# A change to a kernel

A Trainium2 kernel in raw Bass. Each change is traced through the code before it is run; then its result is given, and at the end why.

## The inputs

From the reference program:

~~~python
D_MODEL = 1024
BATCH = 1
SEQ = 256
DEPTH = 2
CHUNK = 64
N_A_LAYERS = DEPTH // 2
N_B_LAYERS = DEPTH - N_A_LAYERS
HEAD_DIM = 64
MIX_WIDTH = D_MODEL
MEM_HEADS = 4
MEM_WIDTH = MEM_HEADS * HEAD_DIM
MIXER_WIDTH = MIX_WIDTH - MEM_WIDTH
POOL_WINDOWS = (2, 4, 8, 16)
POOL_GROUPS = len(POOL_WINDOWS)
POOL_GROUP_WIDTH = MIXER_WIDTH // POOL_GROUPS
ATTN_HEADS = MIXER_WIDTH // HEAD_DIM
KV_HEADS = 4
GQA_GROUP = ATTN_HEADS // KV_HEADS
WINDOW = 128
WINDOW_CHUNKS = WINDOW // CHUNK
ROT_DIM = HEAD_DIM // 4
ROPE_THETA = 500000.0
D_FF = ((8 * D_MODEL // 3 + 127) // 128) * 128
N_MEM = 256
EPS = 1e-6
NEG_INF = -1e30
kernel_name = 'hybrid_pool_swa_sink_yoco_encoder'
_drawn_inputs = setup_inputs
def setup_inputs(seed: int = 0) -> dict:
    key = jax.random.key(seed)
    ks = jax.random.split(key, 26)
    def nrm(k, shape, fan_in):
        return jax.random.normal(k, shape, jnp.float32) * (fan_in ** -0.5)
    def gain(k, shape):
        return 1.0 + 0.05 * jax.random.normal(k, shape, jnp.float32)
    start = jax.random.randint(ks[2], (BATCH, 1), 0, 4096, dtype=jnp.int32) * CHUNK
    positions = (start + jnp.arange(SEQ, dtype=jnp.int32)[None, :]).astype(jnp.int32)
    return {
        'x': jax.random.normal(ks[0], (BATCH, SEQ, D_MODEL), jnp.float32),
        'mem': jax.random.normal(ks[1], (BATCH, N_MEM, D_MODEL), jnp.float32),
        'positions': positions,
        'ffn1_norm': gain(ks[3], (DEPTH, D_MODEL)),
        'ffn1_w_gate_up': nrm(ks[4], (DEPTH, D_MODEL, 2 * D_FF), D_MODEL),
        'ffn1_w_down': nrm(ks[5], (DEPTH, D_FF, D_MODEL), D_FF),
        'mix_norm': gain(ks[6], (DEPTH, D_MODEL)),
        'w_in': nrm(ks[7], (DEPTH, D_MODEL, MIX_WIDTH), D_MODEL),
        'w_out': nrm(ks[8], (DEPTH, MIX_WIDTH, D_MODEL), MIX_WIDTH),
        'pool_w': nrm(ks[9], (N_A_LAYERS, POOL_GROUPS, POOL_GROUP_WIDTH, POOL_GROUP_WIDTH), POOL_GROUP_WIDTH),
        'pool_scale': gain(ks[10], (N_A_LAYERS, MIXER_WIDTH)),
        'attn_q_norm': gain(ks[11], (N_B_LAYERS, HEAD_DIM)),
        'attn_sinks': 0.5 * jax.random.normal(ks[12], (N_B_LAYERS, ATTN_HEADS), jnp.float32),
        'kv_norm': gain(ks[13], (D_MODEL,)),
        'w_kv': nrm(ks[14], (D_MODEL, 2 * KV_HEADS * HEAD_DIM), D_MODEL),
        'k_norm': gain(ks[15], (HEAD_DIM,)),
        'mem_norm': gain(ks[16], (DEPTH, D_MODEL)),
        'w_mem_kv': nrm(ks[17], (DEPTH, D_MODEL, 2 * MEM_WIDTH), D_MODEL),
        'mem_q_norm': gain(ks[18], (DEPTH, HEAD_DIM)),
        'mem_k_norm': gain(ks[19], (DEPTH, HEAD_DIM)),
        'ffn2_norm': gain(ks[20], (DEPTH, D_MODEL)),
        'ffn2_w_gate_up': nrm(ks[21], (DEPTH, D_MODEL, 2 * D_FF), D_MODEL),
        'ffn2_w_down': nrm(ks[22], (DEPTH, D_FF, D_MODEL), D_FF),
    }
def setup_inputs(seed=0):
    import zlib
    import numpy as np
    out = dict(_drawn_inputs(seed))
    spreads = {}
    factors = {'attn_q_norm': 8.0,
     'attn_sinks': 8.0,
     'kv_norm': 7.912,
     'k_norm': 8.0,
     'mem_norm': 8.0,
     'mem_q_norm': 8.0,
     'mem_k_norm': 8.0}
    for name, (base, spread) in spreads.items():
        noise = np.random.default_rng([zlib.crc32(name.encode()), seed]).standard_normal(out[name].shape)
        drawn = base * np.exp(spread * noise) if base else spread * noise
        out[name] = __import__('jax').numpy.asarray(drawn.astype(out[name].dtype))
    for name, factor in factors.items():
        out[name] = (out[name] * factor).astype(out[name].dtype)
    return out
~~~

## The kernel

This version passes the check below. Parts that the changes do not touch are left out, as marked.

~~~python
from contextlib import ExitStack
import numpy as np
import concourse.bass as bass
from concourse import mybir
F32 = mybir.dt.float32
F32R = mybir.dt.float32r
I32 = mybir.dt.int32
ALU = mybir.AluOpType
ACT = mybir.ActivationFunctionType
AX = mybir.AxisListType
P = 128
D = 1024
S = 256
# ... lines 14 to 17 left out
STEPS = FF // FB
HD = 64
MIXER = 768
NHA = MIXER // HD
KVH = 4
GQA = NHA // KVH
MEMH = 4
GROUPS = 4
GW = MIXER // GROUPS
GC = GW // 2
WINDOWS = (2, 4, 8, 16)
CHUNK = 64
# ... lines 30 to 50 left out
def weight_slots():
    used = [0] * SLOTS
    base = 0
# ... lines 54 to 82 left out
GAIN_ROWS = [("ffn1_norm", 0, 2), ("mem_norm", 2, 2), ("mix_norm", 4, 2), ("ffn2_norm", 6, 2), ("kv_norm", 8, 1)]
GAINS = 9
FIRST_GAINS = 2
# ... lines 86 to 92 stand in the diff
STEP_OF = {"H0": 0, "H2": 1, "H3": 2, "H45": 3, "H7": 4, "H8": 5}
HEADNORMS = ["mk0", "mq0", "k1", "mk1", "qa1", "qm1"]
HEADSUMS = ["mk0", "mq0", "k1", ("qa1", 0), ("qa1", 1), "mk1", ("qm1", 0), ("qm1", 1)]
# ... lines 96 to 98 left out
QUERY_BANK = (6, 7, 1, 3)
ROUNDS = [("mem", 0, 0, MEMH, 2 * P), ("mem", 1, 0, MEMH, 2 * P),
# ... lines 101 to 108 stand in the diff
          ("Y1", 0, 0): 0, ("Y1", 0, 1): 3, ("Y1", 1, 0): 2, ("Y1", 1, 1): 7}
SMALL_LOADS = 28
BLOCK = 32
BLOCKS = P // BLOCK
EARLY = max(WINDOWS)
POOL_CHUNKS = MIXER // P
# ... lines 115 to 119 left out
SOFT = 1024
def shape_constants():
    ident = np.eye(P, dtype=np.float32)
    t = np.arange(S)
    band = np.zeros((S, GROUPS, S), np.float32)
# ... lines 125 to 130 left out
    early = 1.0 / np.minimum(np.arange(EARLY) + 1, np.array(WINDOWS)[group][:, :, None])
# ... lines 132 to 140 left out
def encoder_kernel(nc, a, out):
    with ExitStack() as ctx:
        def sb(name, shape, dt=F32):
            return ctx.enter_context(nc.sbuf_tensor(name, shape, dt))
        def sem(name):
            return ctx.enter_context(nc.semaphore(name))
        ps = ctx.enter_context(nc.psum_tensor("ps", [P, 8, 512], F32))
# ... lines 148 to 152 left out
        ycat = sb("ycat", [P, NT, D])
# ... lines 154 to 156 left out
        both = sb("mainT", [P, KC, 2, S], F32R)
# ... lines 158 to 170 left out
        kv_sb = sb("kv_sb", [P, NT, 512])
        mkv_sb = sb("mkv_sb", [P, NT, 512])
# ... lines 173 to 183 left out
        pT = sb("pT", [P, 2, SOFT])
# ... lines 185 to 191 left out
        v_mixed = sb("v_mixed", [P, KVH * HD])
# ... lines 193 to 212 left out
        den = sb("den", [P, 2, 8])
# ... lines 214 to 240 left out
        turned = [[sem(f"turned{t}{b}") for b in range(2)] for t in range(NT)]
# ... lines 242 to 276 left out
        qT_ready = sem("qT_ready")
# ... lines 278 to 285 left out
        probs_scaled = sem("probs_scaled")
        score_done = sem("score_done")
        max_ready = sem("max_ready")
        probs_ready = sem("probs_ready")
        probs_turned = sem("probs_turned")
# ... lines 291 to 297 stand in the diff
        pool_step = sem("pool_step")
        out_landed = sem("out_landed")
        def all_used(eng, unit):
            s, c = unit
            eng.wait_ge(weights_used[s], c * 2 + 2)
        def product_done(eng, t, first_done, count, unit):
            if t == 0:
                eng.wait_ge(first_done, count)
            else:
                all_used(eng, unit)
        SUM_STAGES = ["ffn0", "out0", "ffn1", "ffn2", "out1", "ffn3"]
        SUM_BASE = [0, 3, 5, 8, 11, 13]
        def sum_of(eng, r, t, b):
            name = SUM_STAGES[r]
            if name.startswith("ffn"):
                if (t, b) == (1, 1):
                    all_used(eng, UNIT[name, "end"])
                else:
                    eng.wait_ge(sum_done, SUM_BASE[r] + 2 * t + b + 1)
            elif t == 0:
                eng.wait_ge(sum_done, SUM_BASE[r] + b + 1)
            else:
                all_used(eng, column_units(name, b)[1])
        def half(w, b):
# ... lines 322 to 330 stand in the diff
            return slice(2 * part, 2 * part + 2)
        def first_turned_view(t, part):
            k = 2 * part
            return ps[:, FIRST_BANKS[t][part], k * P:(k + 2) * P].rearrange("p (k t) -> p k t", k=2)
        def first_gain(k):
            g = SPLIT_GAIN["H0"] * KC + k
# ... lines 337 to 355 left out
        def turned_view(name, t, b):
            if name == "M":
                return mem_turned[b][:, :, t * P:(t + 1) * P]
            return ps[:, turn_bank(name, t, b), :].rearrange("p (k t) -> p k t", k=4)
        def slots(r):
            kind, t, h0, nh, width = ROUNDS[r]
            return [(w * (nh // 2) + q, w, q, 2 * q + w) for w in range(2) for q in range(nh // 2)]
        def score_view(r):
            kind, t, h0, nh, width = ROUNDS[r]
            bank = ROUND_BANK[r]
            return ps[:, bank:bank + 2, 0:nh // 2 * width].rearrange("p w (q k) -> p w q k", k=width)
        def scale_view(r):
            kind, t, h0, nh, width = ROUNDS[r]
# ... lines 369 to 372 left out
            first = 8 * t + (4 if kind == "mem" else 0)
            return head_rs[:, HEADNORMS.index("qm1"), first:first + 4]
        def scaled_by(r):
            kind, t, h0, nh, width = ROUNDS[r]
            if r < LAYER_ROUNDS[0][1]:
                return head_no("mq0")
            return head_no(("qa1" if (kind, h0) == ("band", 0) else "qm1", t))
# ... lines 380 to 382 left out
            return x.rearrange("p (w q) -> p w q", w=2)
        def probs_view(r):
# ... lines 385 to 396 stand in the diff
            return ps[:, ROUND_BANK[t], 0:2 * P].rearrange("p (k t) -> p k t", k=2)
        def z_bank(l, t, n):
# ... lines 399 to 402 left out
        def _(sp):
# ... lines 404 to 410 left out
            def load(unit, b, parts, turn=0):
                s, c = unit
                if not isinstance(turn, int) or c + turn > 0:
                    sp.wait_ge(lo_ready[s], (c + turn) * 2 + (b - 1))
# ... lines 415 to 423 left out
            def load_down(name, i, unit=None, halves=(0, 1)):
                turn = i if unit is None else 0
# ... lines 426 to 463 left out
            for name, n in STAGES:
                if n == 0:
                    load_gate_up(name, 1, (1, 0) if name == "ffn0" else (0, 1))
                    if name == "ffn0":
                        sp.dma_start(ycat[:, :, :], a["mem"][0].rearrange("(t p) d -> p t d", p=P)).then_inc(mem_landed, 16)
# ... lines 469 to 490 left out
        def _(pool):
# ... lines 492 to 575 left out
            pool.wait_ge(head_ready, HEADREADY.index("k1") + 1)
# ... lines 577 to 592 left out
        def _(act):
            def high(stage, unit, j, halves=(0, 1), turn=0):
                s, c = unit
                landings = 32 if s == UNIT["ffn0", 1][0] else 0
                for b in halves:
                    act.wait_ge(raw_landed[s][b], (c + turn) * 32 + landings)
                    if not isinstance(turn, int) or c + turn > 0:
                        act.wait_ge(weights_used[s], (c + turn) * 2 + (b - 1))
# ... lines 601 to 612 left out
            def turned_copy(r):
                kind, t, h0, nh, width = ROUNDS[r]
                act.wait_ge(o_done, 2 * (r - 1))
                part = nh * width // 2
                for b in range(2):
                    act.wait_ge(probs_turned, 2 * r + b + 1)
                    nc.scalar.copy(pT[:, r % 2, b * part:(b + 1) * part],
                                   ps[:, ROUND_BANK[r] + b, 0:part]).then_inc(pT_by_act, 1)
            def high_unit(name, m, halves=(0, 1)):
                high(name, UNIT[name, m], unit_part(name, m)[1], halves)
# ... lines 623 to 638 left out
            def split(name, t, b):
                if name in SCALES:
                    act.wait_ge(scaled[t][b], scale_no(name, t, b))
                    src = scaled_view(t, b)
# ... lines 643 to 653 stand in the diff
            def parts(f, c, fb):
                if fb == 0:
                    act.wait_ge(gu_done, f * STEPS + c + 1)
                elif isinstance(c, int) and (f, c) == (0, 0):
# ... lines 658 to 681 left out
                    first_x_hi[0] if part == 0 else split_hi[0][0], 1)
            def split_gained(part):
# ... lines 684 to 690 stand in the diff
                                               scale=first_gain(k))
                ins.then_inc(first_x_hi[1] if part == 0 else split_hi[1][0], 1)
            def ffn(f, norm, after, behind=None):
# ... lines 694 to 696 left out
                def first_step():
                    if f == 0:
                        parts(f, 0, 0)
                        high(name, gate[1], 1, (1,), turn=1)
# ... lines 701 to 733 left out
                last = STEPS - 1
# ... lines 735 to 752 left out
                act.wait_ge(act_ready, (e0 + last) * 2 + 2)
# ... lines 754 to 776 left out
            def query_copy(n, t):
# ... lines 778 to 786 left out
                ins.then_inc(qT_ready, 1)
# ... lines 788 to 802 left out
            def query_squares(n, t):
                i = QUERIES.index((n, t))
                act.wait_ge(z_ready, 2 * NT + i + 1)
                before = ("qa1", 0) if i == 1 else "mk1" if i == 2 else ("qm1", 0)
                if i > 0:
                    act.wait_ge(head_summed, head_no(before))
                nc.scalar.activation(head_scratch, query_view(n, t), ACT.Square).then_inc(q_squared, 1)
            def memory_high(t):
                act.wait_ge(o_done, 2 * (t + 1))
# ... lines 812 to 819 left out
            def exponentials(r):
                kind, t, h0, nh, width = ROUNDS[r]
# ... lines 822 to 829 stand in the diff
                    ins = nc.scalar.activation(probs_view(r)[:, n, :], score_view(r)[:, w, q, :], ACT.Exp,
                                               bias=neg_max[:, r % 2, n:n + 1], scale=scale_view(r)[:, head:head + 1],
                                               accum_out=den[:, r % 2, n:n + 1])
                    if q == nh // 2 - 1:
                        ins.then_inc(probs_ready, 1)
# ... lines 835 to 860 left out
            def pool_split_out(name, after):
                high_unit(name, 0)
                split(after, 0, 0)
                high_unit(name, 1)
                split(after, 1, 0)
                row_sum(after, 0)
                split(after, 0, 1)
# ... lines 868 to 875 stand in the diff
                high_unit(name, 1)
                row_sum(after, 0)
                row_sum(after, 1)
                split(after, 1, 1)
            ffn(0, "H0", "H2")
            high_unit("z0b", 0)
            high_unit("z0b", 1)
            high_unit("z0a", 0)
# ... lines 884 to 894 left out
            for i, (left, right) in enumerate(POOL_BANKS):
                act.wait_ge(pooled_done, i + 1)
                if left == right:
                    for c, rows in enumerate((slice(0, HD), slice(HD, P))):
                        nc.scalar.copy(pooledT[left][rows, :],
                                       ps[rows, SUM_BANK + i, c * S:(c + 1) * S]).then_inc(pooled_ready, 1)
# ... lines 901 to 919 left out
            for t in range(NT):
                product_done(act, t, kv_done, 1, UNIT["kv", 1])
                act.wait_ge(row_scaled, row_scaled_no("H45", t))
                nc.scalar.activation(kv_sb[:, t, :], ps[:, KV_BANK + t, :], ACT.Copy,
                                     scale=row_scale("H45", t)).then_inc(kv_ready, 1)
# ... lines 925 to 934 left out
            high_unit("z1b", 0)
# ... lines 936 to 938 left out
            high_unit("z1b", 1)
            exponentials(3)
# ... lines 941 to 947 stand in the diff
            z_copy(1, 1, 1)
            split("Y1", 0, 0)
            query_squares(1, 1)
            split("Y1", 1, 0)
            high_unit("out1", 1, (1,))
            exponentials(4)
# ... lines 954 to 964 stand in the diff
        @block.vector
        def _(dve):
# ... lines 967 to 971 left out
            def low(stage, unit, j, halves=(0, 1), turn=0):
                s, c = unit
                for b in halves:
                    dve.wait_ge(hi_ready[s], (c + turn) * 2 + (b + 1))
# ... lines 976 to 992 left out
                                        ALU.subtract).then_inc(lo_ready[s] if k % 2 else first_lo, 1)
            def low_unit(name, m, halves=(0, 1)):
# ... lines 995 to 1001 stand in the diff
                nc.vector.tensor_tensor(scaled_view(t, b), turned_view(name, t, b),
                                        gain_col[:, g:g + 4].unsqueeze(2).to_broadcast([P, 4, P]),
                                        ALU.mult).then_inc(scaled[t][b], 1)
            def split(name, t, b):
# ... lines 1006 to 1009 left out
                nc.vector.tensor_tensor(lo, scaled_view(t, b) if name in SCALES else turned_view(name, t, b),
                                        hi.bitcast(F32), ALU.subtract).then_inc(split_lo[t][b], 1)
            def scale_first(part):
# ... lines 1013 to 1019 stand in the diff
                                        ALU.mult).then_inc(first_scaled, 1)
            def split_first(part):
                if part == 0:
                    dve.wait_ge(first_x_hi[0], 1)
                else:
                    dve.wait_ge(split_hi[0][0], split_no("H0"))
# ... lines 1026 to 1028 left out
            def split_gained(part):
                if part == 0:
                    dve.wait_ge(first_x_hi[1], 1)
                else:
                    dve.wait_ge(split_hi[1][0], split_no("H0"))
# ... lines 1034 to 1056 left out
            def gate_scale(f, c, fb):
# ... lines 1058 to 1060 left out
                nc.vector.tensor_tensor(silu_g[:, fb, :], silu_g[:, fb, :], rs_rows, ALU.mult).then_inc(gate_ready, 1)
# ... lines 1062 to 1064 left out
            def gated(f, c, fb):
                dve.wait_ge(silu_ready, (f * STEPS + c) * 2 + (fb + 1))
                nc.vector.scalar_tensor_tensor(out=act_f[:, fb, :], in0=act_f[:, fb, :], scalar=0.5,
                                               in1=silu_g[:, fb, :], op0=ALU.mult, op1=ALU.mult).then_inc(act_ready, 1)
# ... lines 1069 to 1075 left out
            def residual(r, norm, t, b):
# ... lines 1077 to 1082 left out
                nc.vector.scalar_tensor_tensor(out=part, in0=ps[:, SUM_BANK + 2 * t + b, :], scalar=weight, in1=part,
                                               op0=ALU.mult, op1=ALU.add).then_inc(h_ready[t][b], 1)
            def ffn(f, norm, after, behind=None):
# ... lines 1086 to 1121 left out
                last = STEPS - 1
# ... lines 1123 to 1143 left out
                if after is None:
                    residual(r, norm, 0, 0)
                    part = h[:, 1, 512:1024]
                    nc.vector.scalar_tensor_tensor(out=part, in0=ps[:, SUM_BANK + 3, :], scalar=row_scale(norm, 1),
                                                   in1=part, op0=ALU.mult, op1=ALU.add).then_inc(last_added, 1)
# ... lines 1149 to 1151 left out
                    for e in range(2):
                        dve.wait_ge(last_done, e + 1)
                        part = h[:, 1, 512 + e * 256:512 + (e + 1) * 256]
                        nc.vector.scalar_tensor_tensor(out=part, in0=ps[:, GU_BANK + e, 0:256],
                                                       scalar=row_scale(norm, 1), in1=part,
                                                       op0=ALU.mult, op1=ALU.add).then_inc(h_ready[1][1], 1)
# ... lines 1158 to 1173 left out
            def kv_copy(dst, done, ready, base, name, norm, bank, t):
                product_done(dve, t, done, base // NT + 1, UNIT[name, 1])
                dve.wait_ge(row_scaled, row_scaled_no(norm, t))
                nc.vector.tensor_scalar(dst[:, t, :], ps[:, bank + t, :], row_scale(norm, t), None,
                                        ALU.mult).then_inc(ready, 1)
            def head_sums(name):
# ... lines 1180 to 1184 left out
                nc.vector.tensor_reduce(head_ss[:, HEADNORMS.index(name), 0:n], sq, AX.X, ALU.add).then_inc(head_summed, 1)
# ... lines 1186 to 1203 left out
            def query_turn(n, t):
# ... lines 1205 to 1208 left out
                turn_pairs(v, 8, slice(t, t + 1), rot["q"]).then_inc(q_ready, 1)
# ... lines 1210 to 1246 left out
            def maxima(r):
                kind, t, h0, nh, width = ROUNDS[r]
# ... lines 1249 to 1251 left out
                if r >= 2:
                    dve.wait_ge(probs_ready, 2 * (r - 1))
# ... lines 1254 to 1257 left out
                if kind == "band":
# ... lines 1259 to 1262 left out
                    nc.vector.tensor_scalar(neg, mx, -1.0, None, ALU.mult).then_inc(max_ready, 1)
                else:
                    nc.vector.scalar_tensor_tensor(out=slot_order(neg), in0=slot_order(mx), scalar=-1.0, in1=scale_of,
                                                   op0=ALU.mult, op1=ALU.mult).then_inc(max_ready, 1)
            def reciprocals(r):
                kind, t, h0, nh, width = ROUNDS[r]
                dn = den[:, r % 2, 0:nh]
                dve.wait_ge(probs_ready, 2 * r + 2)
                if kind == "band":
                    link(nc.vector.tensor_tensor(dn, dn, sink_p[:, r % 2, 0:nh], ALU.add))
                link(nc.vector.reciprocal(dn, dn))
            def probs_scale(r):
                kind, t, h0, nh, width = ROUNDS[r]
                reciprocals(r)
                for b in range(2):
                    n = slice(b * nh // 2, (b + 1) * nh // 2)
                    nc.vector.tensor_tensor(probs_view(r)[:, n, :], probs_view(r)[:, n, :],
                                            den[:, r % 2, n].unsqueeze(2).to_broadcast([P, nh // 2, width]),
                                            ALU.mult).then_inc(probs_scaled, 1)
            def turned_copy(r):
                kind, t, h0, nh, width = ROUNDS[r]
                if r >= 2:
                    dve.wait_ge(o_done, 2 * (r - 1))
                part = nh * width // 2
                for b in range(2):
# ... lines 1288 to 1305 stand in the diff
                residual(r, None, 0, 0)
                low_unit(name, 0, (1,))
# ... lines 1308 to 1316 left out
                residual(r, None, 1, 1)
                split(after, 0, 1)
# ... lines 1319 to 1325 stand in the diff
                low_unit(name, 0, (1,))
                residual(r, None, 0, 1)
# ... lines 1328 to 1357 left out
            def pooled_share():
                dve.wait_ge(pooled_ready, 6)
                dve.wait_ge(consts_landed, 16 * SMALL_LOADS)
                for part, first in ((pooled_last, 4), (pooled_first, 0)):
                    n = part.shape[1]
                    nc.vector.tensor_tensor(part[:, :, 0:EARLY], part[:, :, 0:EARLY], early_share[:, first:first + n, :],
                                            ALU.mult).then_inc(pooled_shared, 1)
# ... lines 1365 to 1376 left out
            def pool_low(n, t):
                cols = slice(0, 512) if n == 0 else slice(512, MIXER)
                dve.wait_ge(row_scaled, row_scaled_no("H2", t))
                dve.wait_ge(z_ready, Z_ORDER.index((0, n)) * NT + t + 1)
                nc.vector.scalar_tensor_tensor(out=zp_lo[:, t, cols], in0=ps[:, z_bank(0, t, n), 0:cols.stop - cols.start],
                                               scalar=row_scale("H2", t), in1=zp_hi[:, t, cols].bitcast(F32),
                                               op0=ALU.mult, op1=ALU.subtract).then_inc(pool_lo_ready, 1)
# ... lines 1384 to 1428 left out
            def keys():
                dve.wait_ge(kv_ready, NT)
                nc.vector.tensor_copy(v_mixed[0:CHUNK, :], kv_sb[0:CHUNK, 1, 256:512]).then_inc(mixed_ready, 1)
                nc.vector.tensor_copy(v_mixed[CHUNK:P, :], kv_sb[CHUNK:P, 0, 256:512]).then_inc(mixed_ready, 1)
# ... lines 1433 to 1436 left out
                nc.vector.transpose(key_blocks, kv_sb[:, :, 0:KVH * HD]).then_inc(head_ready, 1)
# ... lines 1438 to 1458 left out
            turned_copy(3)
# ... lines 1460 to 1462 left out
            split("Y1", 0, 0)
            query_turn(1, 1)
# ... lines 1465 to 1484 stand in the diff
        @block.tensor
        def _(pe):
            def turn(name, src, t, b):
                for k in range(4):
                    c = (4 * b + k) * P
                    mm = pe.transpose(ps[:, turn_bank(name, t, b), k * P:(k + 1) * P], src[:, t, c:c + P], ident[:, :])
                mm.then_inc(turned[t][b], 1)
            def turn_first(t, part):
# ... lines 1493 to 1496 left out
                mm.then_inc(first_turned[t] if part == 0 else turned[t][0], 1)
# ... lines 1498 to 1518 left out
            def gate_products(units, k, fb, tile, start, stop):
                tokens = slice(0, S) if tile is None else slice(tile * P, (tile + 1) * P)
# ... lines 1521 to 1531 left out
            def first_high(k, blocks):
                s, _ = FIRST_UNIT[k // 4]
                if blocks[0] == 0:
                    for t in range(NT):
                        if k == 0:
                            pe.wait_ge(first_x_lo[t], 1)
                        elif k in (2, 4):
                            pe.wait_ge(split_lo[t][k // 4], split_no("H0"))
# ... lines 1540 to 1590 left out
            def product(units, turn, t, dst, src, split_name, wait_src, hook=None, chunks=range(KC)):
                for k in chunks:
# ... lines 1593 to 1598 left out
                    if t == 0 and kk % 2 == 0:
                        pe.wait_ge(lo_ready[s], (c + turn) * 2 + (kk // 2 + 1))
# ... lines 1601 to 1615 left out
            def ffn(f, norm, after, first_hook=None):
# ... lines 1617 to 1619 left out
                def gate_up_low(c, chunks=tuple(range(KC))):
                    if not isinstance(c, int) or c > 0:
                        pe.wait_ge(up_summed, (c0 + c) * 2 - 1)
                    for i, k in enumerate(chunks):
# ... lines 1624 to 1626 left out
                        before = chunks[i - 1]
# ... lines 1628 to 1732 left out
                last = STEPS - 1
# ... lines 1734 to 1742 left out
                pe.wait_ge(actT_lo_ready, c0 + last + 1)
# ... lines 1744 to 1753 left out
            def turn_heads(y):
# ... lines 1755 to 1758 left out
                else:
                    pe.wait_ge(head_ready, HEADREADY.index(name) + 1)
# ... lines 1761 to 1765 left out
            def turn_query(n, t):
                i = QUERIES.index((n, t))
# ... lines 1768 to 1771 left out
                mm.then_inc(q_turned, 1)
            def scores(r):
# ... lines 1774 to 1781 stand in the diff
                        for w in range(2):
                            rows = slice(w * HD, (w + 1) * HD)
                            qs = mqT[rows, q, :] if r < LAYER_ROUNDS[0][1] else qT[rows, NHA // 2 + q, :]
                            mm = pe.matmul(dst[:, w, q, :], qs[:, t * P:(t + 1) * P], mkT[rows, q, :], start=True, stop=True)
                            if q == nh // 2 - 1:
                                mm.then_inc(score_done, 1)
                        continue
                    pair = []
                    for w in range(2):
                        rows = slice(w * HD, (w + 1) * HD)
                        head = h0 + 2 * q + w
# ... lines 1793 to 1799 left out
                    for to, qs, ks in pair:
                        pe.matmul(to[0:CHUNK, 0:CHUNK], qs[:, P:P + CHUNK], ks[:, P:P + CHUNK], start=True, stop=True)
                    for to, qs, ks in pair:
                        pe.matmul(to[CHUNK:P, :], qs[:, P + CHUNK:S], ks[:, P:S], start=True, stop=True)
                    for to, qs, ks in pair:
                        mm = pe.matmul(to[0:CHUNK, CHUNK:P], qs[:, P:P + CHUNK], ks[:, CHUNK:P], start=True, stop=True)
                        if q == nh // 2 - 1:
                            mm.then_inc(score_done, 1)
            def turn_probs(r):
# ... lines 1809 to 1815 stand in the diff
                    mm.then_inc(probs_turned, 1)
            def memory_values(t):
                for q in range(2):
                    if q == 0:
                        copied(pe, t)
                    for b in range(2):
                        for w in range(2):
                            v = mkv_sb[:, b, 256 + (2 * q + w) * HD:256 + (2 * q + w + 1) * HD]
                            j = (2 * (2 * w + q) + b) * P
                            mm = pe.matmul(memory_out(t)[w * HD:(w + 1) * HD, q, :], v, pT[:, t, j:j + P],
                                           start=b == 0, stop=b == 1)
                            if (q, b) == (1, 1):
# ... lines 1828 to 1882 stand in the diff
                for i, (left, right) in enumerate(POOL_BANKS):
                    if left == right:
# ... lines 1885 to 1888 left out
                        cols = slice(left * P, (left + 1) * P)
# ... lines 1890 to 1905 left out
            def pool_products():
# ... lines 1907 to 1913 left out
                for k in (0, 3):
                    part(k + 1, low, slice(0, P), pool_out(k), stop=True).then_inc(pool_y_done, 1)
                    part(k + 1, high, slice(HD, GW), pool_out(k + 2), stop=True).then_inc(pool_y_done, 1)
# ... lines 1917 to 1919 left out
                for k in (0, 3):
                    part(k + 1, low, slice(P, GW), pool_out(k + 1)[low, :], stop=True).then_inc(pool_y_done, 1)
                    part(k + 1, high, slice(0, HD), pool_out(k + 1)[high, :], stop=True).then_inc(pool_y_done, 1)
            def out_part(l, t, n, j, hook=None, chunks=None):
                mm = product(column_units(f"out{l}", n), 0, t, ps[:, SUM_BANK + 2 * t + n, :], "y", f"Y{l}", l == 1, hook,
                             chunks or range(4 * j, 4 * j + 4))
                if t == 0 and j == 1:
                    mm.then_inc(sum_done, 1)
# ... lines 1928 to 1986 left out
            def first_chunks(k):
                pe.wait_ge(y_lo_ready, NT + POOL_OUT.index(k) + 1)
# ... lines 1989 to 1994 left out
            ffn(1, "H3", "H45", end_tile("H3"))
# ... lines 1996 to 2004 left out
            def first_scores(k):
                if k == 1:
                    pe.wait_ge(z_ready, 3 * NT)
                    pe.wait_ge(qT_ready, 2)
# ... lines 2009 to 2021 left out
            projection(*z1a, z_bank(1, 0, 0), z_done, 0, late_tile("H7"))
# ... lines 2023 to 2027 left out
            turned_values(2)
            pe.wait_ge(mixed_ready, 2)
            turned_values(3)
            pe.wait_ge(qT_ready, 3)
# ... lines 2032 to 2070 stand in the diff
        'pool_w', 'pool_scale', 'attn_q_norm', 'attn_sinks', 'kv_norm', 'w_kv', 'k_norm',
        'mem_norm', 'w_mem_kv', 'mem_q_norm', 'mem_k_norm', 'ffn2_norm', 'ffn2_w_gate_up', 'ffn2_w_down']
def kernel(**inputs):
# ... lines 2074 to 2087 left out
~~~

## The check

Each version is built for the chip and then run in the instruction-level simulator with its race detector on. The run must end, and the outputs must be finite and agree with the reference within bounds. A version can fail by a data race, a semaphore race, a deadlock, NaN or inf, wrong values, a read of memory that it has not written, or a refusal by the build. The simulator fills memory that was never written with NaN and refuses most reads of bytes that still belong to an earlier tile.

## Change 1, to the kernel above

~~~diff
--- before.py
+++ after.py
@@ -86,7 +86,7 @@
 WEIGHT_GAIN = {"mkv0": 2, "mkv1": 3}
 SPLIT_GAIN = {"H0": 0, "H45": 1, "H2": 4, "H7": 5, "H3": 6, "H8": 7, "K45": 8}
 SUMS = ["H0", "M", "H2", "H3", "H45", "H7", "H8"]
-TURNS = ["H0", "H2", "H3", "H45", "H7", "Y1", "H8"]
+TURNS = ["H0", "H2", "H3", "H45", "H7", "H8"]
 SCALES = ["H0", "H2", "H3", "K45", "H45", "H7", "H8"]
 SPLITS = ["H0", "M", "H2", "H3", "K45", "H45", "H7", "Y1", "H8"]
 SPLIT_INTO = {"M": "side", "Y1": "y", "K45": "y"}
@@ -101,8 +101,7 @@
           ("band", 0, 0, 8, P), ("band", 1, 0, 8, P), ("band", 0, 8, 4, P), ("mem", 0, 0, MEMH, 2 * P),
           ("band", 1, 8, 4, P), ("mem", 1, 0, MEMH, 2 * P)]
 LAYER_ROUNDS = [(0, 2), (2, 8)]
-TURNED_ROUNDS = 4
-ACT_COPIED = 2
+ACT_COPIED = (2, 5, 6, 7)
 Z_ORDER = [(0, 1), (0, 0), (1, 0), (1, 1)]
 ROUND_BANK = (6, 4, 4, 6, 4, 6, 4, 6)
 TURN_BANK = {("H0", 0, 1): 0, ("H0", 1, 1): 2,
@@ -291,7 +290,6 @@
         pT_ready = sem("pT_ready")
         pT_by_act = sem("pT_by_act")
         o_done = sem("o_done")
-        o_ready = sem("o_ready")
         angle_ready = sem("angle_ready")
         rope_ready = sem("rope_ready")
         dve_step = sem("dve_step")
@@ -322,9 +320,8 @@
             return w[:, 2 * b:2 * b + 2, :]
         def split_no(name):
             return SPLITS.index(name) + 1
-        def turn_no(name, b):
-            names = [n for n in TURNS if (n, b) != ("Y1", 0)]
-            return names.index("H45" if name == "K45" else name) + 1
+        def turn_no(name):
+            return TURNS.index("H45" if name == "K45" else name) + 1
         def scale_no(name, t, b):
             return SCALES.index(name) + 1 - (b == 0)
         def first_half(part):
@@ -385,12 +382,11 @@
             kind, t, h0, nh, width = ROUNDS[r]
             return probs[:, r % 2, 0:nh * width].rearrange("p (n k) -> p n k", n=nh)
         def copied(eng, r, parts=2):
-            if r == ACT_COPIED:
-                eng.wait_ge(pT_by_act, parts)
+            before = sum(x < r for x in ACT_COPIED)
+            if r in ACT_COPIED:
+                eng.wait_ge(pT_by_act, 2 * before + parts)
             else:
-                eng.wait_ge(pT_ready, 2 * (r - (r > ACT_COPIED)) + parts)
-        def output_no(r):
-            return r + 1 - TURNED_ROUNDS
+                eng.wait_ge(pT_ready, 2 * (r - before) + parts)
         def pool_out(k):
             return ps[:, POOL_OUT_BANK[k], 0:S]
         def memory_out(t):
@@ -643,11 +639,11 @@
                 elif name == "M":
                     act.wait_ge(mem_blocks_turned, b + 1)
                     src = turned_view(name, t, b)
-                elif (name, b) == ("Y1", 0):
-                    act.wait_ge(o_done, 2 * (LAYER_ROUNDS[1][0] + t + 1))
+                elif name == "Y1":
+                    act.wait_ge(o_done, 2 * (LAYER_ROUNDS[1][0] + (t if b == 0 else 3 + 2 * t) + 1))
                     src = turned_view(name, t, b)
                 else:
-                    act.wait_ge(turned[t][b], turn_no(name, b))
+                    act.wait_ge(turned[t][b], turn_no(name))
                     src = turned_view(name, t, b)
                 nc.scalar.copy(tr_hi[SPLIT_INTO.get(name, "main")][:, 4 * b:4 * b + 4, t * P:(t + 1) * P],
                                src).then_inc(split_hi[t][b], 1)
@@ -684,7 +680,7 @@
                 if part == 0:
                     act.wait_ge(first_turned[1], 1)
                 else:
-                    act.wait_ge(turned[1][0], turn_no("H0", 0))
+                    act.wait_ge(turned[1][0], turn_no("H0"))
                 for kk in range(2):
                     k = 2 * part + kk
                     ins = nc.scalar.activation(tr_hi["main"][:, k, P:S], first_turned_view(1, part)[:, kk, :], ACT.Copy,
@@ -822,8 +818,6 @@
                 act.wait_ge(max_ready, r + 1)
                 if r >= 2:
                     act.wait_ge(probs_turned, 2 * (r - 1))
-                if r - 2 >= TURNED_ROUNDS:
-                    act.wait_ge(o_ready, output_no(r - 2))
                 if kind == "band":
                     nc.scalar.activation(sink_p[:, r % 2, 0:nh], sink_p[:, r % 2, 0:nh], ACT.Exp)
                 for n, w, q, head in slots(r):
@@ -868,8 +862,9 @@
                 row_sum(after, 1)
                 split(after, 1, 1)
             def attention_split_out(name, after):
-                high_unit(name, 0)
+                high_unit(name, 0, (0,))
                 split("Y1", 1, 1)
+                high_unit(name, 0, (1,))
                 split(after, 0, 0)
                 split(after, 1, 0)
                 split(after, 0, 1)
@@ -941,7 +936,7 @@
             high_unit("out1", 0)
             z_copy(1, 1, 0)
             query_squares(1, 0)
-            turned_copy(ACT_COPIED)
+            turned_copy(2)
             head_copy(2)
             high_unit("out1", 1, (0,))
             query_copy(1, 0)
@@ -954,11 +949,14 @@
             exponentials(5)
             high_unit("out1", 2, (0,))
             query_copy(1, 1)
+            turned_copy(5)
             high_unit("out1", 2, (1,))
             split("Y1", 0, 1)
             exponentials(6)
             exponentials(7)
+            turned_copy(6)
             high_unit("out1", 3)
+            turned_copy(7)
             table_of(ACT.Silu)
             attention_split_out("ffn3", "H8")
             ffn(3, "H8", None)
@@ -995,7 +993,7 @@
                 low(name, UNIT[name, m], unit_part(name, m)[1], halves)
             def scale(name, t, b):
                 g = SPLIT_GAIN[name] * KC + 4 * b
-                dve.wait_ge(turned[t][b], turn_no(name, b))
+                dve.wait_ge(turned[t][b], turn_no(name))
                 if name == "H45":
                     dve.wait_ge(split_lo[t][b], split_no("K45"))
                     dve.wait_ge(split_hi[t][b], split_no("K45"))
@@ -1013,7 +1011,7 @@
                 if part == 0:
                     dve.wait_ge(first_turned[0], 1)
                 else:
-                    dve.wait_ge(turned[0][0], turn_no("H0", 0))
+                    dve.wait_ge(turned[0][0], turn_no("H0"))
                 g = SPLIT_GAIN["H0"] * KC + 2 * part
                 nc.vector.tensor_tensor(scaled_view(0, 0)[:, first_half(part), :], first_turned_view(0, part),
                                         gain_col[:, g:g + 2].unsqueeze(2).to_broadcast([P, 2, P]),
@@ -1288,18 +1286,6 @@
                     dve.wait_ge(probs_turned, 2 * r + b + 1)
                     nc.vector.tensor_copy(pT[:, r % 2, b * part:(b + 1) * part],
                                           ps[:, ROUND_BANK[r] + b, 0:part]).then_inc(pT_ready, 1)
-            def probs_copy(r):
-                turned_copy(r)
-                reciprocals(r)
-            def output(r):
-                kind, t, h0, nh, width = ROUNDS[r]
-                base = h0 * HD + (MIXER if kind == "mem" else 0)
-                dve.wait_ge(o_done, 2 * (r + 1))
-                nc.vector.tensor_tensor(
-                    ycat[:, t, base:base + nh * HD].rearrange("p (q w d) -> p q w d", w=2, d=HD),
-                    ps[:, ROUND_BANK[r], 0:nh * HD].rearrange("p (q w d) -> p q w d", w=2, d=HD),
-                    den[:, r % 2, 0:nh].rearrange("p (w q) -> p q w", w=2).unsqueeze(3).to_broadcast([P, nh // 2, 2, HD]),
-                    ALU.mult).then_inc(o_ready, 1)
             def pool_split_out(name, after):
                 r = SUM_STAGES.index("out0")
                 low_unit(name, 0, (0,))
@@ -1319,7 +1305,6 @@
                 scaled_split(after, 1, 1)
             def attention_split_out(name, after):
                 r = SUM_STAGES.index("out1")
-                output(7)
                 low_unit(name, 0, (0,))
                 residual(r, None, 0, 0)
                 split("Y1", 1, 1)
@@ -1465,20 +1450,18 @@
             maxima(4)
             maxima(5)
             low_unit("out1", 1, (1,))
+            probs_scale(4)
             split("Y1", 1, 0)
-            probs_copy(4)
-            probs_copy(5)
-            output(4)
+            probs_scale(5)
+            turned_copy(4)
             query_sums(1, 1)
             low_unit("out1", 2, (0,))
-            output(5)
             maxima(6)
             split("Y1", 0, 1)
             maxima(7)
-            probs_copy(6)
+            probs_scale(6)
             low_unit("out1", 2, (1,))
-            output(6)
-            probs_copy(7)
+            probs_scale(7)
             low_unit("out1", 3)
             attention_split_out("ffn3", "H8")
             ffn(3, "H8", None)
@@ -1774,8 +1757,6 @@
                 kind, t, h0, nh, width = ROUNDS[r]
                 dst = score_view(r)
                 if r >= 2:
-                    if r - 2 >= TURNED_ROUNDS:
-                        pe.wait_ge(o_ready, output_no(r - 2))
                     copied(pe, r - 2)
                 for q in range(nh // 2):
                     if kind == "mem":
@@ -1809,7 +1790,7 @@
                 kind, t, h0, nh, width = ROUNDS[r]
                 blocks = nh * width // P // 2
                 for b in range(2):
-                    pe.wait_ge(probs_scaled if r < TURNED_ROUNDS else probs_ready, 2 * r + b + 1)
+                    pe.wait_ge(probs_scaled, 2 * r + b + 1)
                     for j in range(blocks):
                         c = (b * blocks + j) * P
                         mm = pe.transpose(ps[:, ROUND_BANK[r] + b, j * P:(j + 1) * P], probs[:, r % 2, c:c + P], ident[:, :])
@@ -1828,55 +1809,37 @@
                                 mm.then_inc(o_done, 1)
             def turned_values(r):
                 kind, t, h0, nh, width = ROUNDS[r]
-                dst = turned_view("Y1", t, 0)
-                if t == 0:
+                if h0 == 0 and kind == "band":
+                    dst = turned_view("Y1", t, 0)
+                else:
+                    dst = turned_view("Y1", t, 1)[:, 0:2, :] if kind == "band" else turned_view("Y1", t, 1)[:, 2:4, :]
+                if r == 2:
                     pe.wait_ge(mkv_ready, NT + 1)
-                else:
+                elif r == 3:
                     pe.wait_ge(z_ready, 3 * NT + 1)
+                elif r == 4:
+                    pe.wait_ge(qT_ready, 4)
                 copied(pe, r)
                 for q in range(nh // 2):
-                    for w in range(2):
-                        g = (h0 + 2 * q + w) // GQA * HD
-                        rows, first = slice(w * HD, (w + 1) * HD), (w * nh // 2 + q) * P
-                        v = kv_sb[:, t, 256 + g:256 + g + HD]
-                        if t == 0:
-                            mm = pe.matmul(dst[rows, q, :], v, pT[:, r % 2, first:first + P], start=True, stop=True)
-                        else:
-                            pe.matmul(dst[rows, q, 0:CHUNK], v_mixed[:, g:g + HD], pT[:, r % 2, first:first + CHUNK],
-                                      start=True, stop=True)
-                            mm = pe.matmul(dst[rows, q, CHUNK:P], v, pT[:, r % 2, first + CHUNK:first + P],
-                                           start=True, stop=True)
-                        if q == nh // 2 - 1:
-                            mm.then_inc(o_done, 1)
-            def values(r):
-                kind, t, h0, nh, width = ROUNDS[r]
-                for n, w, q, head in slots(r):
-                    last = n == nh - 1
-                    if q == 0:
-                        copied(pe, r, w + 1)
-                    dst = ps[:, ROUND_BANK[r], head * HD:(head + 1) * HD]
-                    if kind == "mem":
-                        v = mkv_sb[:, :, 256 + head * HD:256 + (head + 1) * HD]
-                        for b in range(2):
-                            j = (2 * n + b) * P
-                            for i in range(2):
-                                tokens = slice(i * CHUNK, (i + 1) * CHUNK)
-                                mm = pe.matmul(dst[tokens, :], pT[:, r % 2, j + i * CHUNK:j + (i + 1) * CHUNK], v[:, b, :],
-                                               start=(b == 0), stop=(b == 1))
-                                if last and b == 1:
-                                    mm.then_inc(o_done, 1)
-                        continue
-                    g = (h0 + head) // GQA * HD
-                    v = kv_sb[:, t, 256 + g:256 + g + HD]
-                    turned_probs = pT[:, r % 2, n * P:(n + 1) * P]
-                    early = pe.matmul(dst[0:CHUNK, :], turned_probs[:, 0:CHUNK], v if t == 0 else v_mixed[:, g:g + HD],
-                                      start=True, stop=True)
-                    late = pe.matmul(dst[CHUNK:P, :], turned_probs[:, CHUNK:P], v, start=True, stop=True)
-                    if last:
-                        early.then_inc(o_done, 1)
-                        late.then_inc(o_done, 1)
-            def turn_y(l, t, b):
-                turn(f"Y{l}", ycat, t, b)
+                    for b in range(2 if kind == "mem" else 1):
+                        for w in range(2):
+                            rows, slot = slice(w * HD, (w + 1) * HD), w * nh // 2 + q
+                            if kind == "mem":
+                                v = mkv_sb[:, b, 256 + (2 * q + w) * HD:256 + (2 * q + w + 1) * HD]
+                                first = (2 * slot + b) * P
+                                mm = pe.matmul(dst[rows, q, :], v, pT[:, r % 2, first:first + P], start=b == 0, stop=b == 1)
+                            else:
+                                g, first = (h0 + 2 * q + w) // GQA * HD, slot * P
+                                v = kv_sb[:, t, 256 + g:256 + g + HD]
+                                if t == 0:
+                                    mm = pe.matmul(dst[rows, q, :], v, pT[:, r % 2, first:first + P], start=True, stop=True)
+                                else:
+                                    pe.matmul(dst[rows, q, 0:CHUNK], v_mixed[:, g:g + HD], pT[:, r % 2, first:first + CHUNK],
+                                              start=True, stop=True)
+                                    mm = pe.matmul(dst[rows, q, CHUNK:P], v, pT[:, r % 2, first + CHUNK:first + P],
+                                                   start=True, stop=True)
+                            if q == nh // 2 - 1 and b == (1 if kind == "mem" else 0):
+                                mm.then_inc(o_done, 1)
             def pooled():
                 pe.wait_ge(band_ready, 3)
                 reach = P + EARLY
@@ -2032,39 +1995,32 @@
             scores(4)
             scores(5)
             def part_01(k):
-                if k == 2:
+                if k == 3:
                     turn_probs(4)
             def part_10(k):
                 if k == 0:
                     turn_query(1, 1)
+                elif k == 1:
                     turn_probs(5)
-                    values(4)
-                elif k == 2:
-                    pe.wait_ge(qT_ready, 4)
+                elif k == 3:
+                    turned_values(4)
+                    turned_values(5)
                     scores(6)
-                    values(5)
-                elif k == 3:
-                    pe.wait_ge(o_ready, output_no(5))
-                    turn_y(1, 0, 1)
                     scores(7)
-            def part_11(k):
-                if k == 2:
-                    turn_probs(6)
             def end_00(k):
                 if k == 4:
+                    turn_probs(6)
+            def end_01(k):
+                if k == 4:
                     turn_probs(7)
-                    values(6)
-                elif k == 7:
-                    values(7)
-            def end_01(k):
-                if k == 5:
-                    pe.wait_ge(o_ready, output_no(7))
-                    turn_y(1, 1, 1)
+                elif k == 6:
+                    turned_values(6)
+                    turned_values(7)
             out_part(1, 0, 0, 0)
             out_part(1, 0, 1, 0, part_01)
             out_part(1, 1, 0, 0, part_10)
             pe.wait_ge(split_lo[0][1], split_no("Y1"))
-            out_part(1, 1, 1, 0, part_11)
+            out_part(1, 1, 1, 0)
             attention_out_ends("H8", end_00, end_01)
             ffn(3, "H8", None, end_tile("H8"))
 _INS = ['x', 'mem', 'positions', 'ffn1_norm', 'ffn1_w_gate_up', 'ffn1_w_down', 'mix_norm', 'w_in', 'w_out',
~~~

### Trace

1. The diff, in order.
- `TURNS` drops "Y1"; `turn_no` loses its `b`. Semaphores `turned[t][b]`.
- `ACT_COPIED` becomes (2, 5, 6, 7); `TURNED_ROUNDS`, `o_ready` and `output_no` go. `copied` counts `pT_by_act` and `pT_ready` anew.
- ACT `split("Y1", t, 1)` waits on `o_done`; `exponentials` drops its `o_ready` wait.
- ACT `attention_split_out` splits `high_unit(name, 0)` in halves; ACT gains `turned_copy` 5, 6 and 7.
- DVE loses `probs_copy` and `output`; `probs_scale` covers 4 to 7.
- PE: `scores` drops `o_ready`, `turn_probs` always waits `probs_scaled`, `turned_values` serves rounds 2 to 7, `values` and `turn_y` go, and the hooks are rearranged.

2. Turn counts. Does any Y1 half still increment `turned`? `turn_y` is removed, and both Y1 halves are now written by matmuls that increment `o_done`. "H8" becomes number 6 for both halves: H0, H2, H3, H45, H7, H8 are the remaining turns. The old `turn_no` gave H8 b=1 number 7, which counted the removed turn. This closes.

3. Copy counts. Rounds copied by DVE are 0, 1, 3, 4. `copied(3)`: before=1, `pT_ready` 2*(3-1)+2=6, the third DVE copy. `copied(4)`: 2*3+2=8, the fourth. ACT rounds 2, 5, 6, 7 give `pT_by_act` 2, 4, 6, 8. Each engine issues its copies in that order, so no count is early.

4. Output counts. `turned_values(r)` increments `o_done` at the last q, once per w; a mem round only at b=1. That makes 2 a round, 16 in all. `split("Y1", 0, 1)` waits 2*(2+3+0+1)=12, after rounds 4 and 5, which fill Y1 (0,1). `split("Y1", 1, 1)` waits 2*(2+3+2+1)=16, after 6 and 7. The columns also fit: band heads 8..11 go to slots 0:2 and memory heads to 2:4.

5. `pT` reuse. `pT[:, r % 2]` for round 5 was last read by round 3; ACT `turned_copy(5)` waits `o_done` 8, rounds 0..3. Round 6 waits 10 (round 4), round 7 waits 12 (round 5). DVE `turned_copy(4)` waits 6. All close.

6. `probs` and `den` reuse. `exponentials(6)` overwrites `probs` slot 0; it waits `probs_turned` 10, after round 4's transposes. Those follow `probs_scaled` 10, and DVE reads `den` in that same scaling instruction. So the lost `o_ready` wait has a substitute. Rounds 5 and 7 give 12 likewise.

7. Score banks. `ROUND_BANK` is (6, 4, 4, 6, 4, 6, 4, 6); each round takes banks B and B+1. `scores(6)` in banks 4/5 waits `copied(4)`, and `scores(7)` in 6/7 waits `copied(5)`=4 on `pT_by_act`. Transposed probabilities are read out before overwriting. Transposes of 6 write banks 4/5 after `probs_scaled`, hence after the exponentials read the scores.

8. Accumulation. In a mem round, does a `start` for w=1 clear w=0's partial sum? Outputs at partitions 0..63 and 64..127 are different quadrants, and the Trainium skill's PSUM page limits the clear to the bank and quadrants written. Order is q, b, w, so q=1 starts only after q=0 has finished. The sums survive.

9. Y1 (0,1), bank 3. Query (1,1) uses `QUERY_BANK` 3; round 4 waits `qT_ready` 4, after its read. Both values calls sit at `part_10` k=3, and round 5 has only bank 3 to write, not banks 6/7. No overlap with score banks.

10. Y1 (1,1). `TURN_BANK` prints `("Y1", 1, 1): 7`. Round 7 also owns bank 7: `turn_probs(7)` with b=1 writes `ps[:, ROUND_BANK[7] + 1, ...]` = bank 7. It has blocks = 4*256/128/2 = 4, so columns 0..511, the whole bank. ACT `turned_copy(7)` reads `ps[:, 7, 0:512]` at b=1 and then makes `pT_by_act` 8.
`end_01` runs `turn_probs(7)` at k=4, then at k=6 `turned_values(6)` before `turned_values(7)`.
Round 6 is band, t=1, h0=8: `dst` is `turned_view("Y1", 1, 1)[:, 0:2, :]`, bank 7 columns 0..255, both partition halves.

11. Does a wait protect that write? `turned_values(6)` has no branch for r=6; it only calls `copied(pe, 6)`. There before=2, so the wait is `pT_by_act` >= 6, met by ACT `turned_copy(6)`. ACT issues `turned_copy(6)`, `high_unit("out1", 3)`, `turned_copy(7)`; values 7 and 8 come only with the last. The wait of 8 belongs to `turned_values(7)`, later on PE.

12. Could the chunks between k=4 and k=6 supply the order? The printed wait in `product` is `lo_ready` at even kk. Even if k=6 uses the second half of out1's unit 3, that comes through `high_unit("out1", 3)`, which ACT issues before `turned_copy(7)`. DVE's `low_unit("out1", 3)` follows `probs_scale(7)`, not any copy of round 7. Some lines of `product` and `attention_out_ends` are left out; the printed chain shows nothing that awaits ACT's bank 7 read. The old code put `turn_y(1, 1, 1)` behind `o_ready` for output 7, itself behind round 7's copy; that wait is gone.

13. Consequence. PE may write bank 7 while ACT reads the same bytes or has not read them yet. The Trainium skill's PSUM page says TensorE writing and ScalarE reading one bank and quadrant together is a collision, and MATMULs do not wait for ACT.

14. Hang check. DVE `probs_scale(4)` leads to PE `turn_probs(4)` at k=3 of `part_01`, then DVE `turned_copy(4)`. `turn_probs(5)` waits on `probs_scale(5)`, ahead of that copy on DVE. ACT `turned_copy(5)` precedes `split("Y1", 0, 1)`, which needs its product. `turned_values(6)` needs only earlier ACT work, and halving `high_unit(name, 0)` puts Y1's last split before half 1. No cycle appears in the printed lines.

15. Weighing: counts, slots and accumulation hold. The unordered accesses to bank 7 exist whatever the timing, and come before any output comparison. Wrong values would follow only if the write wins. The forecast is a data race between `turned_values(6)` and ACT `turned_copy(7)`.

Verdict before the run: it fails with a data race (chance of passing: 6 in 100).

### Result

The version failed with a data race.

~~~text
PsumBankConflict: PSUM bank conflict (core 0): Activation READ(ps) and the earlier PE WRITE(ps) both use PSUM bank 7, partitions 0-31, and nothing orders them: the earlier instruction is PE instruction #3746 and engine Activation is only synchronized with PE instructions through #3734.
Prior Instruction I-5685 :  PE Matmult out=[dt.float32@ps_set+3776:[[4096, 64], [1, 64]]] in=[dt.float32@pT_set+192:[[2048, 128], [1, 64]], dt.float32@kv_sb_set+960:[[1024, 128], [1, 64]]] start_tensor_calc=True stop_tensor_calc=True tile_size=(128, 64) tile_position=(0, 0)  update:S[o_done]++1
Current Instruction I-1930 : ACT TensorCopy wait:S[probs_turned]>=16 out=[dt.float32@pT_set+1536:[[2048, 128], [1, 512]]] in=[dt.float32@ps_set+3584:[[4096, 128], [1, 512]]]  update:S[pT_by_act]++1
~~~

## Trying a fix

Steps 10 to 12 found this: I-5685 belongs to `turned_values(6)` writing bank 7, and I-1930, waiting `probs_turned` 16, is the b=1 read of `turned_copy(7)`. PE must await both copies of round 7, `pT_by_act` 8, before `turned_values(6)` writes; `copied` awaits only 6.

~~~diff
--- before.py
+++ after.py
@@ -1820,4 +1820,6 @@
                 elif r == 4:
                     pe.wait_ge(qT_ready, 4)
+                elif r == 6:
+                    copied(pe, 7)
                 copied(pe, r)
                 for q in range(nh // 2):
~~~

`copied(pe, 7)` waits `pT_by_act` 8, whose last increment follows the read of bank 7. The new risk is a deadlock, but `turned_copy(7)` needs `probs_turned` 16, issued at k=4 ahead of this wait, and `o_done` 12, complete after round 5; neither depends on rounds 6 or 7. `high_unit("out1", 3)` comes before it on ACT and likely needs only earlier products. A hidden fault in left-out tail lines is the remaining doubt. Chance of passing: 86 in 100.

The patched version passed the check.

The run confirms the added wait in the simulator, not on a chip. It cures the race; the later wait for 6 is redundant, and round 6's values no longer overlap round 7's copies. "neither depends on rounds 6 or 7" is false: `turn_probs(6)` and `turn_probs(7)` raise `probs_turned` to 16. "likely needs only earlier products" guessed at left-out lines.

## Why change 1 failed

The deciding rule is the one the check's message states: two engines' uses of one PSUM bank on the same 32-partition quadrant need an order between them. A wait for a round's own copied operand does not supply it when another round's data still lies in the destination bank.

Before the change, `turn_y(1, 1, 1)` stood behind `o_ready` of output 7. A chip could be harmed: the Trainium skill's PSUM page reports a collision error and wrong reads when the accesses coincide, and a write landing first replaces the probabilities.

The trace in hindsight. The forecast was right, and steps 10 and 11 decided it. Recounted, the copy counts, the `o_done` targets, the bank columns and blocks = 4 all hold.

Step 15 is false in "Wrong values would follow only if the write wins": by the same page colliding reads also return wrong data, so a coincident access suffices.

Step 12 left open what the left-out lines of `product` and `attention_out_ends` might order; the message settles that doubt, since it finds nothing ordering the two accesses. Step 14's doubt about a hang is settled for the simulator by the patched version, whose wait is stronger. No second fault was named.

To carry over. When an accumulating or output tile is moved into a PSUM bank that another round still uses, check that the order before its first write covers every earlier use by another engine of that bank in the quadrants written, not just the copy of the round's own operand.
